# A change to a kernel

A Trainium2 kernel in raw Bass. Each change is traced through the code before it is run; then its result is given, and at the end why.

## The inputs

From the reference program:

~~~python
D_MODEL = 1024
BATCH = 1
SEQ = 128
DEPTH = 1
DEC_BATCH = 1
DEC_SEQ = 1024
PAST_LEN = 128
GRID_W = 64
CHUNK = 128
EPS = 1e-6
SSD_HEADS = 8
SSD_HEADDIM = 64
SSD_WIDTH = SSD_HEADS * SSD_HEADDIM
SSD_GROUPS = 2
SSD_STATE = 128
SSD_CONV = 5
XBC_DIM = SSD_WIDTH + 2 * SSD_GROUPS * SSD_STATE
RET_HEADS = 8
RET_KDIM = 64
RET_VDIM = 64
RET_QK_WIDTH = RET_HEADS * RET_KDIM
RET_V_WIDTH = RET_HEADS * RET_VDIM
ROPE_BASE = 10000.0
MIX_WIDTH = SSD_WIDTH + RET_V_WIDTH
PROJ_WIDTH = SSD_WIDTH + XBC_DIM + 2 * SSD_HEADS + 2 * RET_QK_WIDTH + 2 * RET_V_WIDTH
PEER_HEADS = 8
PEER_NKEYS = 128
PEER_EXPERTS = PEER_NKEYS * PEER_NKEYS
PEER_QDIM = 256
PEER_HALF = PEER_QDIM // 2
PEER_TOPK = 16
PEER_BLOCK = 128
kernel_name = 'hybrid_ssd_retention_peer_diffusion_step'
~~~

## The kernel

This version passes the check below. Parts that the changes do not touch are left out, as marked.

~~~python
from contextlib import ExitStack
import numpy as np
import concourse.bass as bass
from concourse import mybir
F32 = mybir.dt.float32
F32R = mybir.dt.float32r
U32 = mybir.dt.uint32
ALU = mybir.AluOpType
ACT = mybir.ActivationFunctionType
AXX = mybir.AxisListType.X
UPTO = 99
P = 128
D = 1024
KD = D // P
NT = 9
T = NT * P
# ... lines 17 to 20 left out
HD = 64
# ... lines 22 to 27 left out
EPS = 1e-6
NKEY = 128
# ... lines 30 to 33 left out
class Chain:
    def __init__(self, eng, sem):
        self.eng, self.sem, self.base, self.n, self.per = eng, sem, 0, 0, None
    def step(self, n):
        if isinstance(n, int) and n == 0:
            self.n = 0
            return
        if self.per is None:
            self.per = self.n
        assert self.n == self.per
        self.base, self.n = n * self.per, 0
    def link(self, ins):
        ins.then_inc(self.sem, 1)
        self.n += 1
        self.eng.wait_ge(self.sem, self.base + self.n)
# ... lines 49 to 60 left out
                if b != a + 1:
                    pool.sem_clear(range(first, a + 1))
                    first = b
def bcast_rows(row, n=P):
# ... lines 65 to 137 stand in the diff
        sems = []
# ... lines 139 to 145 stand in the diff
        ctx.callback(clear_sems, nc, sems)
        block = ctx.enter_context(nc.Block())
        H = KD // 2
        x_loaded = [sem(f"x{i}") for i in range(3)]
        @block.sync
        def _(sp):
            if v == 1:
                xv = g.x1_d.rearrange("(t p) d -> p t d", p=P)
                for i in range(3):
                    sp.dma_start(g.X[:, 3 * i:3 * i + 3], xv[:, 3 * i:3 * i + 3]).then_inc(x_loaded[i], 16)
        def tiles(eng, body):
            body(0, 0, 0)
            with eng.Fori(0, (NT - 1) // 2) as i:
                body(i * 2 + 1, 1, 1)
                body(i * 2 + 2, 0, 1)
# ... lines 161 to 168 stand in the diff
                    a = act.activation(g.hT[:, k, bass.ds(t * P, P)], g.ps[4 * s + k // 4][:, (k % 4) * P:(k % 4 + 1) * P],
                                       ACT.Identity, bias=g.shift[:, v, k, seq:seq + 1], scale=g.gain[:, v, k, seq:seq + 1])
                a.then_inc(banks_free_a, 1)
            tiles(act, body)
        @block.vector
# ... lines 174 to 188 stand in the diff
            def evac(t, s, seq):
                dve.wait_ge(turned, t + 1)
                for k in range(H, KD):
                    a = dve.tensor_scalar(g.hT[:, k, bass.ds(t * P, P)], g.ps[4 * s + k // 4][:, (k % 4) * P:(k % 4 + 1) * P],
                                          g.gain[:, v, k, seq:seq + 1], g.shift[:, v, k, seq:seq + 1], ALU.mult, ALU.add)
# ... lines 194 to 197 left out
            with dve.Fori(0, (NT - 1) // 2 - 1) as i:
# ... lines 199 to 206 left out
        def _(pe):
            pe.sem_inc(xn_free, 2)
            def body(t, s, seq):
# ... lines 210 to 212 left out
                for k in range(KD):
                    mm = pe.transpose(g.ps[4 * s + k // 4][:, (k % 4) * P:(k % 4 + 1) * P], xn[s][:, k * P:(k + 1) * P],
                                      g.ident[:])
# ... lines 216 to 224 left out
def project_in(nc, g):
    PAD = TAPS // 2
    WID = T + 4 * PAD
    LAT = P + 2 * PAD
    TG = 384
    NB = XBC // P
    NQ = 3
    with ExitStack() as ctx:
        sb = lambda n, s, d=F32: ctx.enter_context(nc.sbuf_tensor(n, s, d))
        sems = []
        sem = lambda n: new_sem(nc, ctx, f"pi_{n}", sems)
        h_hi = sb("pi_h_hi", [P, KD, T], F32R)
        wx, wx_lo = zip(*(twin(nc, ctx, f"wx{i}", [P, KD, P]) for i in range(2)))
# ... lines 238 to 240 left out
        cv = [sb(f"cv{i}", [P, T]) for i in range(2)]
# ... lines 242 to 246 left out
        small, wd_loaded, padded, chain_sem, chain_sem_v = sem("small"), sem("wd"), sem("padded"), sem("chain"), sem("chainv")
        wx_loaded, wt_loaded = [sem("wx0"), sem("wx1")], [sem("wt0"), sem("wt1")]
        block_done, banks_free, pre_ready, pre_free = sem("block"), sem("banksfree"), sem("pre"), sem("prefree")
        conv_done, acc_free, silu_done = sem("conv"), sem("accfree"), sem("silu")
        cv_stored = [sem("cvst0"), sem("cvst1")]
        dt_done, dt_copied, dt_stored = sem("dt"), sem("dtcopied"), sem("dtstored")
# ... lines 253 to 258 stand in the diff
        f = lambda ap: ap.bitcast(F32)
        ctx.callback(clear_sems, nc, sems)
        block = ctx.enter_context(nc.Block())
        def groups(eng, body):
            body(0, 0)
            with eng.Fori(0, 2) as i:
                body(i * 2 + 1, 1)
                body(i * 2 + 2, 0)
        @block.gpsimd
        def _(pool):
# ... lines 269 to 271 left out
            pool.dma_start(cw[:], g.conv_w_cols).then_inc(small, 16)
            pool.dma_start(cb[:], g.conv_b_cols).then_inc(small, 16)
            for s in range(2):
                pool.dma_start(wx[s][:], wv[:, :, 512 + s * P:512 + (s + 1) * P]).then_inc(wx_loaded[s], 16)
            pool.dma_start(wd[:], wv[:, :, 512 + XBC:REST0]).then_inc(wd_loaded, 16)
            pool.dma_start(wt[0][:], wv[:, :, 0:512]).then_inc(wt_loaded[0], 16)
            pool.dma_start(wt[1][:], wv[:, :, REST0:REST0 + 512]).then_inc(wt_loaded[1], 16)
            with pool.Fori(0, NB // 2 - 1) as i:
                for s in range(2):
                    pool.wait_ge(block_done, i * 2 + s + 1)
                    pool.dma_start(wx[s][:], wv[:, :, bass.ds(i * (2 * P) + (512 + (2 + s) * P), P)]).then_inc(wx_loaded[s], 16)
            for j in range(3):
                pool.wait_ge(group_done, j + 1)
                c = REST0 + (j + 1) * 512
# ... lines 286 to 291 stand in the diff
                sp.sem_inc(st_stored[s], 16)
            with sp.Fori(0, NB // 2) as i:
                for s in range(2):
                    sp.wait_ge(silu_done, i * 2 + s + 1)
# ... lines 296 to 306 stand in the diff
            for s in range(NQ):
                sp.wait_ge(st_stored[s], 16 * (5 * NT // NQ + 1))
        @block.tensor
        def _(pe):
            with pe.Fori(0, NB // 2) as i:
                for s in range(2):
                    pe.wait_ge(wx_lo_ready, i * 2 + s + 1)
                    pe.wait_ge(banks_free, i * 2 + s + 1)
                    for q in range(T // TG):
                        cols = slice(q * TG, (q + 1) * TG)
                        pe.wait_ge(h_lo_ready, q + 1)
                        for k in range(KD):
                            for m, (w, h) in enumerate(((wx_hi, h_hi), (wx_hi, g.hT_lo), (wx_lo, h_hi))):
                                mm = pe.matmul(g.ps[3 * s + q][:, 0:TG], w[s][:, k, :], h[:, k, cols],
# ... lines 321 to 323 left out
            for t in range(NT):
                rows = slice(t * P, (t + 1) * P)
                for k in range(KD):
                    for m, (h, w) in enumerate(((h_hi, wd_hi), (h_hi, wd_lo), (g.hT_lo, wd_hi))):
# ... lines 328 to 331 left out
            def group(grp, s):
                pe.wait_ge(wt_lo_ready, grp + 1)
                for t in range(NT):
                    rows = slice(t * P, (t + 1) * P)
                    if not (isinstance(grp, int) and t < NQ):
                        pe.wait_ge(tile_copied, grp * NT + (t - NQ + 1))
# ... lines 338 to 342 left out
                pe.wait_ge(tile_done, grp * NT + NT)
                pe.sem_inc(group_done, 1)
            groups(pe, group)
        @block.scalar
        def _(act):
            act.sem_inc(banks_free, 2)
            def split_x(n, s, i):
                act.wait_ge(wx_loaded[s], i * 16 + 16)
                act.activation(wx_hi[s][:], wx[s][:], ACT.Copy).then_inc(wx_hi_ready, 1)
# ... lines 352 to 354 left out
            for q in range(T // TG):
                cols = slice(q * TG, (q + 1) * TG)
                act.activation(h_hi[:, :, cols], g.hT[:, :, cols], ACT.Copy).then_inc(h_hi_ready, 1)
# ... lines 358 to 360 left out
            act.wait_ge(small, 32)
            def copy_in(n, s, i):
# ... lines 363 to 366 left out
                for q in range(1, T // TG):
# ... lines 368 to 371 left out
            def silu(n, s, i):
                act.wait_ge(conv_done, n + 1)
                act.wait_ge(cv_stored[s], i * 16 + 16)
                act.activation(cv[s][:, 0:P], acc[s][:, 0:P], ACT.Silu, bias=cb[:, bass.ds(n, 1)]).then_inc(chain_sem, 1)
                act.activation(cv[s][:, P:T], acc[s][:, LAT:LAT + T - P], ACT.Silu, bias=cb[:, bass.ds(n, 1)]).then_inc(chain_sem, 1)
                act.wait_ge(chain_sem, n * 2 + 2)
                act.sem_inc(silu_done, 1)
                act.sem_inc(acc_free, 1)
            with act.Fori(0, NB // 2 - 1) as i:
# ... lines 381 to 386 left out
            act.activation(wd_hi[:], wd[:], ACT.Copy).then_inc(wd_hi_ready, 1)
            split_t(0)
            silu(NB - 2, 0, NB // 2 - 1)
# ... lines 390 to 395 stand in the diff
                for t in range(NT):
                    act.wait_ge(tile_done, grp * NT + t + 1)
                    act.wait_ge(st_stored[t % NQ], grp * (16 * NT // NQ) + (t // NQ) * 16 + 16)
                    act.activation(st[t % NQ][:], g.ps[t % NQ][:], ACT.Copy).then_inc(tile_copied, 1)
            for grp in range(5):
                group(grp, grp % 2)
                if grp < 3:
                    split_t(grp + 2)
        @block.vector
        def _(dve):
            dve.sem_inc(pre_free, 2)
            dve.sem_inc(acc_free, 2)
            def rest_x(n, s):
                dve.wait_ge(wx_hi_ready, n + 1)
                dve.tensor_tensor(wx_lo[s][:], wx[s][:], f(wx_hi[s][:]), ALU.subtract).then_inc(wx_lo_ready, 1)
            def rest_t(j):
                dve.wait_ge(wt_hi_ready, j + 1)
                dve.tensor_tensor(wt_lo[j % 2][:], wt[j % 2][:], f(wt_hi[j % 2][:]), ALU.subtract).then_inc(wt_lo_ready, 1)
            for q in range(T // TG):
                cols = slice(q * TG, (q + 1) * TG)
                dve.wait_ge(h_hi_ready, q + 1)
                dve.tensor_tensor(g.hT_lo[:, :, cols], g.hT[:, :, cols], f(h_hi[:, :, cols]), ALU.subtract).then_inc(h_lo_ready, 1)
                if q < 2:
                    rest_x(q, q)
            dve.wait_ge(small, 32)
            def conv(n, s):
# ... lines 422 to 424 left out
                for tap in range(TAPS):
                    w = cw[:, bass.ds(n, 1), tap]
# ... lines 427 to 429 left out
                    else:
                        z = dve.scalar_tensor_tensor(acc[s][:], x, w, acc[s][:], ALU.mult, ALU.add)
# ... lines 432 to 435 left out
            with dve.Fori(0, NB // 2 - 1) as i:
# ... lines 437 to 440 left out
            dve.wait_ge(wd_hi_ready, 1)
            dve.tensor_tensor(wd_lo[:], wd[:], f(wd_hi[:]), ALU.subtract).then_inc(wd_lo_ready, 1)
            rest_t(0)
# ... lines 444 to 451 stand in the diff
    with ExitStack() as ctx:
        sb = lambda n, s, d=F32: ctx.enter_context(nc.sbuf_tensor(n, s, d))
        sems = []
        sem = lambda n: new_sem(nc, ctx, f"dc_{n}", sems)
# ... lines 456 to 466 left out
        def _(sp):
            for dst, src in ((x[:, 0:NT, :], g.tok_d[:, 5 * 512:].rearrange("(t p) c -> p t c", p=P)),
                             (x[:, NT, :], g.ret_logits), (bias[:], g.dt_biases), (alog[:], g.a_logs),
                             (tri[:], g.tri_d), (g.sel[:], g.sel_d), (g.mneg[:], g.mneg_d)):
                sp.dma_start(dst, src).then_inc(loaded, 16)
# ... lines 472 to 547 left out
    mm = pe.matmul(bank[:], g.ident[:], g.mneg[:, q // 2], start=True, stop=False, skip_group_check=True)
    for h in range(4):
        mm = pe.matmul(bank[:, h * P:(h + 1) * P], g.sel[:, 4 * q + h, :], g.cumT[:, bass.ds(r * P, P)],
                       start=False, stop=(h == 3), skip_group_check=True)
# ... lines 552 to 555 left out
def backward_states(nc, g):
    with ExitStack() as ctx:
        sb = lambda n, s, d=F32: ctx.enter_context(nc.sbuf_tensor(n, s, d))
        sems = []
        sem = lambda n: new_sem(nc, ctx, f"bw_{n}", sems)
# ... lines 561 to 567 left out
        small, zeroed, loaded = sem("small"), sem("zeroed"), [sem("ld0"), sem("ld1")]
# ... lines 569 to 580 left out
        def _(sp):
            sp.dma_start(rope[:], g.rope_d.rearrange("(t p) c -> p t c", p=P)).then_inc(small, 16)
            sp.dma_start(g.SB[:, NT, :], g.ssd_bwd_T).then_inc(small, 16)
            sp.dma_start(g.SBr[:, NT, :], g.ret_bwd_T).then_inc(small, 16)
# ... lines 585 to 594 left out
        def _(act):
            def copy(n, s, t, a, b):
# ... lines 597 to 602 left out
                act.dma_start(g.rec_d[bass.ds(t * P, P), :], rec[s][:]).then_inc(rec_stored[s], 16)
# ... lines 604 to 622 left out
        def _(dve):
            own = Chain(dve, chain)
            dve.wait_ge(small, 48)
# ... lines 626 to 678 left out
def forward_scan(nc, g):
    with ExitStack() as ctx:
        sb = lambda n, s, d=F32: ctx.enter_context(nc.sbuf_tensor(n, s, d))
        sems = []
        sem = lambda n: new_sem(nc, ctx, f"fw_{n}", sems)
# ... lines 684 to 702 left out
        small, loaded, x_stored = sem("small"), [sem("ld0"), sem("ld1")], [sem("xs0"), sem("xs1")]
# ... lines 704 to 719 left out
        def _(sp):
            for dst, src in ((skip[:], bcast_rows(g.skip_row)), (nw[:], bcast_rows(g.ssm_w)), (gw[:], bcast_rows(g.gn_w)),
                             (gb[:], bcast_rows(g.gn_b)), (g1[:, 0], bcast_rows(g.mod_d[0, 2 * D:3 * D])),
                             (g1[:, 1], bcast_rows(g.mod_d[1, 2 * D:3 * D])), (wo, g.w_out.rearrange("(k p) n -> p k n", p=P))):
                sp.dma_start(dst, src).then_inc(small, 16)
# ... lines 725 to 727 left out
            def load(n, s, seq, b):
# ... lines 729 to 731 left out
                for dst, src in ((zvg[s][:, 0:W_], g.tok_d[rows, 0:W_]), (zvg[s][:, W_:], g.tok_d[rows, 3 * W_:5 * W_]),
                                 (bc[s][:], g.xbc_d[4 * P:, :].rearrange("(c p) t -> p c t", p=P)[:, :, rows]),
                                 (rec[s][:], g.rec_d[rows, :]), (xt[s][:], g.x_all[rows, :])):
                    sp.dma_start(dst, src).then_inc(loaded[s], 16)
# ... lines 736 to 746 left out
        def _(pool):
            pool.wait_ge(small, 7 * 16)
            def step(n, s, seq, b):
# ... lines 750 to 753 left out
                pool.tensor_tensor(h8(xw[:]), x8, row8(g.WD, n, 0).unsqueeze(2).broadcast_to([P, HEADS, HD]), ALU.mult).then_inc(weighed, 1)
                pool.tensor_tensor(h8(vw[:]), h8(zvg[s][:, W_:2 * W_]), heads_bcast(g.WD[:, NT, 0:8]), ALU.mult).then_inc(weighed, 1)
                pool.tensor_copy(sr[:, :, 1, :], g.SBr[:, bass.ds(b, 1), :].rearrange("p o (h d) -> p (o h) d", h=HEADS)).then_inc(weighed, 1)
                pool.wait_ge(dec_ready, n * 4 + 4)
                pool.tensor_tensor(dec[:, 8:16, :], dec[:, 8:16, :],
                                   row8(g.DT, n, 1).unsqueeze(2).broadcast_to([P, HEADS, P]), ALU.mult).then_inc(d1_ready, 1)
# ... lines 760 to 764 left out
        def _(act):
            def step(n, s, seq, b):
# ... lines 767 to 785 left out
                act.activation(gate[:, 1, :], zvg[s][:, 2 * W_:], ACT.Silu).then_inc(gates_ready, 1)
                if not isinstance(n, int):
                    turn(n - 1, 1 - s)
                act.wait_ge(ms_ready, n + 1)
                act.activation(st[:], st[:], ACT.Sqrt).then_inc(root_done, 1)
            def turn(n, s):
# ... lines 792 to 796 left out
                act.dma_start(g.x1_d[bass.ds(n * P, P), :], xt[s][:]).then_inc(x_stored[s], 16)
# ... lines 798 to 800 left out
        def _(dve):
# ... lines 802 to 805 left out
            dve.wait_ge(small, 7 * 16)
            PRE = own.n
            def link(ins):
                ins.then_inc(chain, 1)
                own.n += 1
                dve.wait_ge(chain, own.base + own.n + PRE)
            def step(n, s, seq, b):
# ... lines 813 to 857 left out
                dve.sem_inc(ms_ready, 1)
# ... lines 859 to 866 left out
                dve.wait_ge(root_done, n + 1)
# ... lines 868 to 874 left out
            def mix(n, s):
                dve.wait_ge(out_done, n + 1)
                gain = lambda q: g1[:, bass.ds((n + 7) // 8, 1), q * 512:(q + 1) * 512].rearrange("p o (k c) -> p (o k) c", c=P)
                for q in range(2):
                    dve.tensor_tensor(gained[:, 4 * q:4 * q + 4, :], g.ps[6 + q][:].rearrange("p (k c) -> p k c", c=P), gain(q), ALU.mult).then_inc(mixchain, 1)
                dve.wait_ge(mixchain, n * 3 + 2)
                dve.tensor_tensor(xt[s][:].rearrange("p (k c) -> p k c", c=P), xt[s][:].rearrange("p (k c) -> p k c", c=P), gained, ALU.add).then_inc(mixchain, 1)
# ... lines 882 to 886 left out
        def _(pe):
            pe.wait_ge(small, 7 * 16)
            def step(n, s, seq, b):
# ... lines 890 to 913 left out
                for gr in range(2):
                    c = bc[s][:, 2 + gr, :]
                    cols = slice(gr * 256, (gr + 1) * 256)
# ... lines 917 to 921 left out
                for h in range(HEADS):
                    cols = slice(h * HD, (h + 1) * HD)
# ... lines 924 to 930 left out
                for h in range(HEADS):
                    cols = slice(h * HD, (h + 1) * HD)
                    mm = pe.matmul(g.ps[4][:, cols], Mr[:, h, :], zvg[s][:, W_ + h * HD:W_ + (h + 1) * HD], start=True, stop=True)
                mm.then_inc(ret_done, 1)
                for gr in range(2):
                    cols = slice(gr * 256, (gr + 1) * 256)
                    pe.matmul(g.ps[1][:, cols], rec[s][:, W_ + gr * P:W_ + (gr + 1) * P], xw[:, cols], start=True, stop=True)
                for h in range(HEADS):
                    cols = slice(h * HD, (h + 1) * HD)
# ... lines 940 to 970 left out
def score_lists(nc, g):
    CH = ((0, GT * P), (GT * P, GT * P + TE // 2), (GT * P + TE // 2, T))
    f = lambda ap: ap.bitcast(F32)
    with ExitStack() as ctx:
        sb = lambda n, s, d=F32: ctx.enter_context(nc.sbuf_tensor(n, s, d))
        sems = []
        sem = lambda n: new_sem(nc, ctx, f"sl_{n}", sems)
# ... lines 978 to 984 left out
        keys_in, w_loaded = sem("keys"), [sem("w0"), sem("w1")]
# ... lines 986 to 992 left out
        def _(sp):
            for j in range(2):
                sp.dma_start(w[j][:], g.wq_blocks[j]).then_inc(w_loaded[j], 16)
            sp.dma_start(keys, g.keys_T).then_inc(keys_in, 16)
            for j in range(2, NL):
                sp.wait_ge(q_done, 3 * (j - 1))
                sp.dma_start(w[j % 2][:], g.wq_blocks[j]).then_inc(w_loaded[j % 2], 16)
        @block.scalar
        def _(act):
            def split_w(j):
                act.wait_ge(w_loaded[j % 2], 16 * (j // 2 + 1))
# ... lines 1004 to 1087 left out
NE = NKEY
# ... lines 1089 to 1100 left out
def hidden_and_gates(nc, g):
# ... lines 1102 to 1104 left out
    with ExitStack() as ctx:
        sb = lambda n, s, d=F32: ctx.enter_context(nc.sbuf_tensor(n, s, d))
        sems = []
        sem = lambda n: new_sem(nc, ctx, f"hg_{n}", sems)
# ... lines 1109 to 1127 left out
        small, u_loaded, so_stored = sem("small"), psem("ul"), psem("so")
# ... lines 1129 to 1131 left out
        picked, row_loaded, dots_done, gelu_done, added = sem("picked"), psem("row", NU), sem("dots"), sem("gelu"), sem("added")
# ... lines 1133 to 1138 left out
        def _(sp):
            sp.dma_start(uw[0][:], g.u_T[0]).then_inc(u_loaded[0], 16)
            sp.dma_start(uw[1][:], g.u_T[1]).then_inc(u_loaded[1], 16)
            sp.dma_start(iota[:], g.iota_d).then_inc(small, 16)
            sp.sem_inc(so_stored[0], 16)
            sp.sem_inc(so_stored[1], 16)
            def store(e, b):
                sp.wait_ge(act_done, e * 2 + b + 1)
                sp.dma_start(g.s_d[bass.ds(e, 1), :, b * HALF:(b + 1) * HALF].rearrange("o p t -> p (o t)"), so[b][:]).then_inc(so_stored[b], 16)
            def load(e, s):
                sp.wait_ge(u_lo_ready, e - 1)
                sp.dma_start(uw[s][:], g.u_T[bass.ds(e, 1)].rearrange("o p k c -> p (o k) c")).then_inc(u_loaded[s], 16)
# ... lines 1151 to 1160 left out
            for b in range(2):
                sp.wait_ge(so_stored[b], 16 * (NE + 1))
        @block.scalar
        def _(act):
# ... lines 1165 to 1201 left out
            with act.Fori(0, DENSE) as d:
                for k in range(BODY):
# ... lines 1204 to 1209 left out
                    if k == 3:
                        act.wait_ge(copied, d * (2 * PER) + 2 * PER + 2 * R)
                        act.dma_start(g.gates_d.rearrange("b a t -> a b t")[:, :, bass.ds(d * P, P)], out).then_inc(g_stored, 16)
# ... lines 1213 to 1216 left out
            with act.Fori(H2 // 2 + 1, NE // 2 - 1) as j:
                plain(j * 2, 0, j)
                plain(j * 2 + 1, 1, j)
            gelu(NE - 2, 0)
            gelu(NE - 1, 1)
            act.wait_ge(g_stored, 16 * (DENSE + 1))
        @block.gpsimd
        def _(pool):
            def gather(n, table, q, i):
                pool.indirect_dma_start(rows[n % NU], None, table, bass.IndirectOffsetOnAxis(ap=g.pick[q][:, i:i + 1], axis=0)).then_inc(row_loaded[n % NU], 16)
            def low(e):
                pool.wait_ge(u_hi_ready, e + 1)
                pool.tensor_tensor(u_lo[e % 2][:], uw[e % 2][:], f(u_hi[e % 2][:]), ALU.subtract).then_inc(u_lo_ready, 1)
# ... lines 1230 to 1237 stand in the diff
                    turn = slots_between(U1, 8, H1 - 3, e)
                else:
                    turn = range(min(u_slot(e), GT * NSEL), min(u_slot(e + 1), GT * NSEL))
                for n in turn:
                    if n >= NU:
                        pool.wait_ge(dots_done, n - NU + 1)
                    gather(n, g.u_rows, n // NSEL, n % NSEL)
                if e == H2 + 3:
                    pool.wait_ge(dots_done, GT * NSEL)
                for n in slots_between(V1, H2 + 3, NE - 1, e):
# ... lines 1248 to 1253 stand in the diff
            link = own.link
            def dot(n):
                dve.wait_ge(row_loaded[n % NU], 16 * (n // NU + 1))
                z = dve.tensor_tensor_reduce(rows[n % NU], rows[n % NU], g.hrow[:, n // NSEL], 1.0, 0.0, ALU.mult, ALU.add, g.dots[:, n // NSEL, n % NSEL:n % NSEL + 1])
# ... lines 1258 to 1262 left out
            def choose(t, n, many):
                dve.tensor_copy(placef.rearrange("p h s k -> p (h s) k"), g.place[:, t])
                b4 = g.best[:, t].rearrange("p (h s) k -> p h s k", s=2)
                link(dve.tensor_tensor(cand, b4[:, :, 0, :].unsqueeze(3).broadcast_to([P, HEADS, TOPK, TOPK]),
                                       b4[:, :, 1, :].unsqueeze(2).broadcast_to([P, HEADS, TOPK, TOPK]), ALU.add))
# ... lines 1268 to 1271 left out
                dve.tensor_tensor(topv[:, t].rearrange("p (h k) -> p h k", h=HEADS), top, top[:, :, 0:1].broadcast_to([P, HEADS, TOPK]), ALU.subtract)
# ... lines 1273 to 1276 left out
                for s in range(2):
                    link(dve.tensor_tensor(hit, abf[:, s].unsqueeze(2).broadcast_to([P, NSEL, TOPK]), i16, ALU.is_equal))
                    link(dve.tensor_tensor(h4, h4, spread(s), ALU.mult))
                    link(dve.tensor_reduce(idx[:, t, s], hit, AXX, ALU.add))
                    n = dots(n, many // 4)
                return n
            dve.wait_ge(small, 16)
# ... lines 1284 to 1380 left out
def outputs(nc, g):
# ... lines 1382 to 1384 left out
    with ExitStack() as ctx:
        sb = lambda n, s, d=F32: ctx.enter_context(nc.sbuf_tensor(n, s, d))
        sems = []
        sem = lambda n: new_sem(nc, ctx, f"ou_{n}", sems)
# ... lines 1389 to 1394 left out
        g2, lnf, junk, ss = sb("g2", [P, 2, D]), sb("lnfw", [P, D]), sb("fnjunk", [P, D]), sb("fnss", [P, NT])
        rows = [g.hT[:, 4 + i, 0:D] for i in range(NU)]
        v_loaded, a_loaded, row_loaded = psem("vl"), psem("al"), psem("row", NU)
        v_hi_ready, v_lo_ready, a_ready, a_hi_ready, a_lo_ready, o_done = (
            sem(n) for n in ("vhi", "vlo", "a", "ahi", "alo", "o"))
        added, ya_done, small, ms_ready, root_done, chain, fin, stored = (
            sem(n) for n in ("added", "ya", "small", "ms", "root", "chain", "fin", "st"))
# ... lines 1402 to 1405 left out
        def _(sp):
            def loads(p, e, j):
                c0, c1 = span(p)
                for s in range(RING):
                    sp.wait_ge(o_done, p * NE + e + (s + 1))
# ... lines 1411 to 1423 left out
        def _(act):
            def ready(p, e, j, which):
                c0, c1 = span(p)
                for s in which:
                    act.wait_ge(v_loaded[s], j * 16 + (p * NE // RING + 1) * 16)
                    act.activation(v_hi[s][:], vw[s][:], ACT.Copy).then_inc(v_hi_ready, 1)
                    act.wait_ge(a_ready, p * NE + e + (s + 1))
# ... lines 1431 to 1433 left out
            for dst, src in ((x[:], g.x1_d.rearrange("(t p) d -> p t d", p=P)), (g2[:, 0], bcast_rows(g.mod_d[0, 5 * D:6 * D])),
                             (g2[:, 1], bcast_rows(g.mod_d[1, 5 * D:6 * D])), (lnf[:], bcast_rows(g.lnf))):
                act.dma_start(dst, src).then_inc(small, 16)
# ... lines 1437 to 1439 left out
            act.wait_ge(o_done, RING + NE)
# ... lines 1441 to 1445 left out
            act.wait_ge(ms_ready, 1)
            act.activation(ss[:, 0:6], ss[:, 0:6], ACT.Sqrt).then_inc(root_done, 1)
            with act.Fori(NE // RING - 2, NE // RING) as j:
                ready(1, j * RING, j, range(RING))
            act.wait_ge(ms_ready, 2)
            act.activation(ss[:, 6:9], ss[:, 6:9], ACT.Sqrt).then_inc(root_done, 1)
        @block.gpsimd
        def _(pool):
            for n in range(VA + VB):
# ... lines 1455 to 1457 left out
                pool.indirect_dma_start(rows[n % NU], None, g.v_rows, bass.IndirectOffsetOnAxis(ap=g.pick[m % 2][:, m // 2:m // 2 + 1], axis=0)).then_inc(row_loaded[n % NU], 16)
        @block.vector
        def _(dve):
            own = Chain(dve, chain)
            def add_row(n):
# ... lines 1463 to 1467 left out
                dve.scalar_tensor_tensor(g.hrow[:, q], rows[n % NU], g.coef[:, q, i:i + 1], g.hrow[:, q], ALU.mult, ALU.add).then_inc(added, 1)
# ... lines 1469 to 1477 left out
            def square(c, t, y):
                seq = min(t, 1)
# ... lines 1480 to 1482 left out
            def scale(c, t):
                dve.scalar_tensor_tensor(x[:, t], x[:, t], ss[:, c:c + 1], lnf[:], ALU.mult, ALU.mult).then_inc(fin, 1)
# ... lines 1485 to 1488 left out
            dve.wait_ge(small, 64)
            for e in range(NE):
# ... lines 1491 to 1501 left out
                if e == 108:
                    dve.sem_inc(ms_ready, 1)
                if e == 121:
                    dve.wait_ge(root_done, 1)
# ... lines 1506 to 1510 left out
            for i in range(TB):
# ... lines 1512 to 1517 left out
                own.link(dve.tensor_tensor_reduce(junk[:], x[:, t], x[:, t], 1.0 / D, EPS, ALU.mult, ALU.add, ss[:, 6 + i:7 + i]))
            dve.sem_inc(ms_ready, 1)
            dve.wait_ge(root_done, 2)
            own.link(dve.reciprocal(ss[:, 6:9], ss[:, 6:9]))
# ... lines 1522 to 1524 left out
        def _(pe):
            pe.sem_inc(o_done, RING)
            def products(p, e, first=False, last=False):
                for s in range(RING):
                    pe.wait_ge(v_lo_ready, p * NE + e + (s + 1))
                    pe.wait_ge(a_lo_ready, p * NE + e + (s + 1))
                    begin, end = first and s == 0, last and s == RING - 1
                    for t in range(TA if p == 0 else TB):
                        rows_ = slice(t * P, (t + 1) * P)
                        if p == 1 and begin:
                            pe.wait_ge(ya_done, 2 * t + 2)
                        for i, (aa, v) in enumerate(((a_hi, v_hi), (a_hi, v_lo), (a_lo, v_hi))):
# ... lines 1537 to 1540 left out
            for p in range(2):
                products(p, 0, True)
                with pe.Fori(1, NE // RING - 1) as j:
                    products(p, j * RING)
                products(p, NE - RING, last=True)
def program(nc, g, ctx):
    sb = lambda n, s, d=F32: ctx.enter_context(nc.sbuf_tensor(n, s, d))
# ... lines 1548 to 1553 stand in the diff
        norm_transpose(nc, g, 0)
    project_in(nc, g)
    with ExitStack() as mixer:
        sb = lambda n, s, d=F32: mixer.enter_context(nc.sbuf_tensor(n, s, d))
# ... lines 1558 to 1564 left out
    with nc.sbuf_tensor("X1", [P, NT, D], F32) as g.X:
        norm_transpose(nc, g, 1)
    with nc.sbuf_tensor("hrow", [P, GT, D], F32) as g.hrow:
        spare = lambda i: g.hT[:, i, D:T]
        g.pick = [spare(q).bitcast(U32) for q in range(GT)]
        g.gate01 = [spare(2 + q) for q in range(GT)]
        g.dots, g.coef = g.hT[:, 4:6, D:T], g.hT[:, 6:8, D:T]
# ... lines 1572 to 1580 left out
def rope_tables():
    nf = HD // 4
    inv = np.float32(10000.0) ** (-np.arange(nf, dtype=np.float32) / np.float32(nf))
    t = np.arange(T - P)
    out = np.zeros((T, 2, 48), np.float32)
    out[:, :, 0:32] = 1.0
    for half, pos in enumerate((t // 64, t % 64)):
        ang = (pos.astype(np.float32)[:, None] * inv[None, :]).astype(np.float32)
        out[P:, half, 0:16] = out[P:, half, 16:32] = np.cos(ang.astype(np.float64))
        out[P:, half, 32:48] = np.sin(ang.astype(np.float64))
    return np.concatenate([out[:, :, 0:32].reshape(T, 64), out[:, :, 32:].reshape(T, 32)], 1)
def kernel(**inputs):
    import concourse.bacc as bacc
    from concourse.bass_utils import run_bass_kernel_spmd
    A = {k: np.asarray(v) for k, v in inputs.items()}
    f = np.ascontiguousarray
    rows = lambda a: f(np.broadcast_to(a, (P,) + a.shape))
    tok = np.arange(P)
# ... lines 1599 to 1605 stand in the diff
        "ident_d": np.eye(P, dtype=np.float32),
        "w_in": A["w_in"][0],
        "conv_w_cols": f(A["conv_w"][0].reshape(TAPS, XBC // P, P).transpose(2, 1, 0)),
        "conv_b_cols": f(A["conv_b"][0].reshape(XBC // P, P).T),
        "dt_biases": rows(np.concatenate([A["dt_bias_f"][0], A["dt_bias_b"][0]])),
        "a_logs": rows(np.concatenate([A["a_log_f"][0], A["a_log_b"][0]])),
        "ret_logits": rows(np.concatenate([A["ret_logit_f"][0], A["ret_logit_b"][0]])),
        "tri_d": f(np.stack([tok[:, None] <= tok[None], tok[:, None] >= tok[None], tok[:, None] >= 0 * tok[None]], 1).astype(np.float32)),
        "sel_d": f(np.broadcast_to(np.eye(16, dtype=np.float32)[:, :, None], (16, 16, P))),
        "mneg_d": f(np.tile(np.stack([np.where(tok[None] < tok[:, None], NEG, 0), np.where(tok[None] >= tok[:, None], NEG, 0)], 1)
                            .astype(np.float32), (1, 1, 4))),
        "rope_d": rope_tables(),
        "ssd_fwd_T": f(A["state_ssd_fwd"][0, 0].transpose(2, 0, 1).reshape(P, W_)),
        "ssd_bwd_T": f(A["state_ssd_bwd"][0, 0].transpose(2, 0, 1).reshape(P, W_)),
        "ret_fwd_T": f(A["state_ret_fwd"][0, 0].transpose(2, 0, 1).reshape(HD, W_)),
        "ret_bwd_T": f(A["state_ret_bwd"][0, 0].transpose(2, 0, 1).reshape(HD, W_)),
        "skip_row": f(np.repeat(A["d_skip"][0], HD)),
        "ssm_w": A["ssm_norm_w"][0],
        "gn_w": A["ret_gn_w"][0],
        "gn_b": A["ret_gn_b"][0],
        "w_out": A["w_out"][0],
        "peer_wq": A["peer_wq"][0],
        "keys_T": f(A["peer_keys"][0].reshape(2 * HEADS, NKEY, P).transpose(2, 0, 1)),
        "iota_d": f(np.broadcast_to(np.arange(P, dtype=np.float32), (P, P))),
        "u_T": f(A["peer_u"][0].reshape(NKEY, NKEY, KD, P).transpose(1, 3, 2, 0)),
        "peer_v": A["peer_v"][0].reshape(NKEY, NKEY, D),
        "u_rows": A["peer_u"][0],
        "lnf": A["lnf_w"],
# ... lines 1634 to 1640 left out
    for name, shape in scratch.items():
# ... lines 1642 to 1645 left out
    for name, shape in outs.items():
# ... lines 1647 to 1653 left out
~~~

## The check

Each version is built for the chip and then run in the instruction-level simulator with its race detector on. The run must end, and the outputs must be finite and agree with the reference within bounds. A version can fail by a data race, a semaphore race, a deadlock, NaN or inf, wrong values, a read of memory that it has not written, or a refusal by the build. The simulator fills memory that was never written with NaN and refuses most reads of bytes that still belong to an earlier tile.

## Change 1, to the kernel above

~~~diff
--- before.py
+++ after.py
@@ -65,73 +65,72 @@
     return bass.AP(tensor=row.tensor, offset=row.offset, ap=[[0, n]] + list(row.ap)[-1:])
 def modulation(nc, g):
     GW = 512
-    NG = 6 * D // GW
+    NG = 2 * D // GW
     with ExitStack() as ctx:
         sb = lambda n, s, d=F32: ctx.enter_context(nc.sbuf_tensor(n, s, d))
         sems = []
         sem = lambda n: new_sem(nc, ctx, n, sems)
         cT, cs = sb("cT", [P, KD, 2]), sb("cs", [P, KD, 2])
-        wm = [sb(f"wm{i}", [P, KD, GW]) for i in range(3)]
-        bm, row = sb("bmod", [2, 6 * D]), sb("modrow", [2, 6 * D])
-        lnc = sb("lnc", [P, 2, KD, 2])
-        small, x_loaded, row_stored = sem("mod_small"), sem("mod_x"), sem("mod_stored")
-        w_loaded = [sem(f"mod_w{i}") for i in range(3)]
+        wm = [sb(f"wm{i}", [P, KD, GW]) for i in range(NG)]
+        bm, row = sb("bmod", [2, 2 * D]), sb("modrow", [2, 2 * D])
+        lnc, junk = sb("lnc", [P, KD, 2]), sb("modjunk", [P, D])
+        small = sem("mod_small")
+        w_loaded, x_loaded = [sem(f"mod_w{i}") for i in range(NG)], [sem(f"mod_x{i}") for i in range(3)]
         silu_done, group_done, row_done = sem("mod_silu"), sem("mod_group"), sem("mod_row")
-        cols_done, chain_sem = sem("mod_cols"), sem("mod_chain")
+        cols_done, chain_sem, ms_ready, root_done = sem("mod_cols"), sem("mod_chain"), sem("mod_ms"), sem("mod_root")
         wv = g.w_mod.rearrange("(k p) n -> p k n", p=P)
         ctx.callback(clear_sems, nc, sems)
         block = ctx.enter_context(nc.Block())
         @block.sync
         def _(sp):
-            for dst, src in ((cT[:], g.c_cols), (bm[:], g.b_mod2), (lnc[:], g.ln_cols), (g.ident[:], g.ident_d)):
+            for dst, src in ((cT[:], g.c_cols), (bm[:], g.b_mod2[:, 0:2 * D]), (lnc[:], g.ln_cols[:, 0]), (g.ident[:], g.ident_d)):
                 sp.dma_start(dst, src).then_inc(small, 16)
-            for n in range(3):
+            for n in range(NG):
                 sp.dma_start(wm[n][:], wv[:, :, n * GW:(n + 1) * GW]).then_inc(w_loaded[n], 16)
-            with sp.Fori(1, NG // 3) as i:
-                for s in range(3):
-                    sp.wait_ge(group_done, i * 3 + (s - 2))
-                    sp.dma_start(wm[s][:], wv[:, :, bass.ds(i * (3 * GW) + s * GW, GW)]).then_inc(w_loaded[s], 16)
-            sp.dma_start(g.X[:], g.x_all.rearrange("(t p) d -> p t d", p=P)).then_inc(x_loaded, 16)
-            sp.wait_ge(row_done, NG + 3)
-            sp.dma_start(g.mod_d, row[:]).then_inc(row_stored, 16)
-            sp.wait_ge(row_stored, 16)
-            sp.wait_ge(x_loaded, 16)
         @block.scalar
         def _(act):
+            xv = g.x_all.rearrange("(t p) d -> p t d", p=P)
+            for i in range(3):
+                act.dma_start(g.X[:, 3 * i:3 * i + 3], xv[:, 3 * i:3 * i + 3]).then_inc(x_loaded[i], 16)
             act.wait_ge(small, 64)
             act.activation(cs[:], cT[:], ACT.Silu).then_inc(silu_done, 1)
+            act.wait_ge(ms_ready, 1)
+            act.activation(g.rs0, g.rs0, ACT.Sqrt).then_inc(root_done, 1)
         @block.tensor
         def _(pe):
             pe.wait_ge(silu_done, 1)
-            with pe.Fori(0, NG // 3) as i:
-                for s in range(3):
-                    pe.wait_ge(w_loaded[s], i * 16 + 16)
-                    pe.wait_ge(row_done, i * 3 + s + 1)
-                    for k in range(KD):
-                        mm = pe.matmul(g.ps[s][0:2, :], cs[:, k, :], wm[s][:, k, :], start=(k == 0), stop=(k == KD - 1))
-                    mm.then_inc(group_done, 1)
-            pe.wait_ge(row_done, NG + 3)
-            for v, col in enumerate((0, 1, 3, 4)):
+            for n in range(NG):
+                pe.wait_ge(w_loaded[n], 16)
+                for k in range(KD):
+                    mm = pe.matmul(g.ps[n][0:2, :], cs[:, k, :], wm[n][:, k, :], start=(k == 0), stop=(k == KD - 1))
+                mm.then_inc(group_done, 1)
+            pe.wait_ge(row_done, NG)
+            for v in range(2):
                 for k in range(KD):
                     c = (v * KD + k) * 2
-                    mm = pe.matmul(g.ps[3][:, c:c + 2], row[0:2, col * D + k * P:col * D + (k + 1) * P],
+                    mm = pe.matmul(g.ps[NG][:, c:c + 2], row[0:2, v * D + k * P:v * D + (k + 1) * P],
                                    g.ident[0:2, 0:2], start=True, stop=True)
             mm.then_inc(cols_done, 1)
         @block.vector
         def _(dve):
             own = Chain(dve, chain_sem)
-            dve.sem_inc(row_done, 3)
+            for t in range(NT):
+                if t % 3 == 0:
+                    dve.wait_ge(x_loaded[t // 3], 16)
+                own.link(dve.tensor_tensor_reduce(junk[:], g.X[:, t, :], g.X[:, t, :], 1.0, 0.0, ALU.mult, ALU.add, g.rs0[:, t:t + 1]))
+            own.link(dve.tensor_scalar(g.rs0, g.rs0, 1.0 / D, EPS, ALU.mult, ALU.add))
+            dve.sem_inc(ms_ready, 1)
             dve.wait_ge(small, 64)
-            with dve.Fori(0, NG // 3) as i:
-                for s in range(3):
-                    dve.wait_ge(group_done, i * 3 + s + 1)
-                    cols = bass.ds(i * (3 * GW) + s * GW, GW)
-                    dve.tensor_tensor(row[:, cols], g.ps[s][0:2, :], bm[:, cols], ALU.add).then_inc(row_done, 1)
+            for n in range(NG):
+                dve.wait_ge(group_done, n + 1)
+                cols = slice(n * GW, (n + 1) * GW)
+                dve.tensor_tensor(row[:, cols], g.ps[n][0:2, :], bm[:, cols], ALU.add).then_inc(row_done, 1)
+            dve.wait_ge(root_done, 1)
+            own.link(dve.reciprocal(g.rs0, g.rs0))
             dve.wait_ge(cols_done, 1)
-            m = g.ps[3][:, 0:4 * KD * 2].rearrange("p (v k s) -> p v k s", v=4, k=KD)
-            for v in range(2):
-                own.link(dve.tensor_copy(g.shift[:, v], m[:, 2 * v]))
-                own.link(dve.scalar_tensor_tensor(g.gain[:, v], m[:, 2 * v + 1], 1.0, lnc[:, v], ALU.add, ALU.mult))
+            m = g.ps[NG][:, 0:2 * KD * 2].rearrange("p (v k s) -> p v k s", v=2, k=KD)
+            own.link(dve.tensor_copy(g.shift[:, 0], m[:, 0]))
+            own.link(dve.scalar_tensor_tensor(g.gain[:, 0], m[:, 1], 1.0, lnc[:], ALU.add, ALU.mult))
 def norm_transpose(nc, g, v):
     with ExitStack() as ctx:
         sb = lambda n, s, d=F32: ctx.enter_context(nc.sbuf_tensor(n, s, d))
@@ -139,7 +138,8 @@
         sem = lambda n: new_sem(nc, ctx, f"nt{v}_{n}", sems)
         xn = [sb(f"xn{v}{i}", [P, D]) for i in range(2)]
         junk = sb(f"ntjunk{v}", [P, D])
-        ss, rs = sb(f"ntss{v}", [P, NT]), sb(f"ntrs{v}", [P, NT])
+        ss = sb(f"ntss{v}", [P, NT])
+        rs = g.rs0 if v == 0 else sb(f"ntrs{v}", [P, NT])[:]
         chain_sem, ms_ready, root_done, rstd_ready = sem("chain"), sem("ms"), sem("root"), sem("rstd")
         xn_ready, xn_free, turned, banks_free_a, banks_free_v = (
             sem("xn"), sem("xnfree"), sem("turned"), sem("bfa"), sem("bfv"))
@@ -161,8 +161,9 @@
         @block.scalar
         def _(act):
             act.sem_inc(banks_free_a, 2)
-            act.wait_ge(ms_ready, 1)
-            act.activation(rs[:], ss[:], ACT.Sqrt).then_inc(root_done, 1)
+            if v == 1:
+                act.wait_ge(ms_ready, 1)
+                act.activation(rs[:], ss[:], ACT.Sqrt).then_inc(root_done, 1)
             def body(t, s, seq):
                 act.wait_ge(turned, t + 1)
                 for k in range(H):
@@ -174,15 +175,16 @@
         def _(dve):
             own = Chain(dve, chain_sem)
             dve.sem_inc(banks_free_v, 2)
-            for t in range(NT):
-                if v == 1 and t % 3 == 0:
-                    dve.wait_ge(x_loaded[t // 3], 16)
-                own.link(dve.tensor_tensor_reduce(junk[:], g.X[:, t, :], g.X[:, t, :], 1.0, 0.0, ALU.mult, ALU.add,
-                                                  ss[:, t:t + 1]))
-            own.link(dve.tensor_scalar(ss[:], ss[:], 1.0 / D, EPS, ALU.mult, ALU.add))
-            dve.sem_inc(ms_ready, 1)
-            dve.wait_ge(root_done, 1)
-            own.link(dve.reciprocal(rs[:], rs[:]))
+            if v == 1:
+                for t in range(NT):
+                    if t % 3 == 0:
+                        dve.wait_ge(x_loaded[t // 3], 16)
+                    own.link(dve.tensor_tensor_reduce(junk[:], g.X[:, t, :], g.X[:, t, :], 1.0, 0.0, ALU.mult, ALU.add,
+                                                      ss[:, t:t + 1]))
+                own.link(dve.tensor_scalar(ss[:], ss[:], 1.0 / D, EPS, ALU.mult, ALU.add))
+                dve.sem_inc(ms_ready, 1)
+                dve.wait_ge(root_done, 1)
+                own.link(dve.reciprocal(rs[:], rs[:]))
             def scale(t, s):
                 dve.wait_ge(xn_free, t + 1)
                 dve.tensor_scalar(xn[s][:], g.X[:, t, :], rs[:, bass.ds(t, 1)], None, ALU.mult).then_inc(xn_ready, 1)
@@ -253,6 +255,10 @@
         tile_done, tile_copied, group_done = sem("tile"), sem("tilecopied"), sem("group")
         st_stored = [sem(f"st{i}") for i in range(NQ)]
         wv = g.w_in.rearrange("(k p) n -> p k n", p=P)
+        wm, cb2 = [sb(f"wmr{i}", [P, D]) for i in range(2)], sb("cboth", [P, 2, D])
+        col, bcol, lnc = sb("modcol", [P, 4, KD, 2]), sb("bmodcol", [P, 4, KD, 2]), sb("lnc2", [P, KD, 2])
+        mod_small, mod_silu, wm_loaded, mod_done, mod_all, mod_stored, mod_chain = (
+            sem("msmall"), sem("msilu"), [sem("wm0"), sem("wm1")], sem("mdone"), sem("mall"), sem("mstored"), sem("mchain"))
         h_hi_ready, h_lo_ready = sem("hhi"), sem("hlo")
         wx_hi_ready, wx_lo_ready, wd_hi_ready, wd_lo_ready, wt_hi_ready, wt_lo_ready = (
             sem(n) for n in ("wxhi", "wxlo", "wdhi", "wdlo", "wthi", "wtlo"))
@@ -286,6 +292,10 @@
                 pool.dma_start(wt[j % 2][:], wv[:, :, c:c + 512]).then_inc(wt_loaded[j % 2], 16)
         @block.sync
         def _(sp):
+            for seq in range(2):
+                sp.dma_start(cb2[:, seq], bcast_rows(g.c_rows[seq])).then_inc(mod_small, 16)
+            sp.dma_start(bcol[:], g.b_mod_cols).then_inc(mod_small, 16)
+            sp.dma_start(lnc[:], g.ln_cols[:, 1]).then_inc(mod_small, 16)
             for s in range(2):
                 sp.sem_inc(cv_stored[s], 16)
             for s in range(NQ):
@@ -296,11 +306,23 @@
                     sp.dma_start(g.xbc_d[bass.ds(i * (2 * P) + s * P, P), :], cv[s][:]).then_inc(cv_stored[s], 16)
             sp.wait_ge(dt_copied, 1)
             sp.dma_start(g.tok_d[:, 5 * 512:].rearrange("(t p) c -> p t c", p=P), dts[:]).then_inc(dt_stored, 16)
-            def store(grp, s):
+            def load_mod(n):
+                if n >= 2:
+                    sp.wait_ge(mod_done, 2 * (n - 1))
+                sp.dma_start(wm[n % 2][:], g.w_modT[n]).then_inc(wm_loaded[n % 2], 16)
+            load_mod(0)
+            load_mod(1)
+            for grp in range(5):
                 for t in range(NT):
+                    if 2 <= grp * NT + t < 4 * KD:
+                        load_mod(grp * NT + t)
                     sp.wait_ge(tile_copied, grp * NT + t + 1)
                     sp.dma_start(g.tok_d[t * P:(t + 1) * P, bass.ds(grp * 512, 512)], st[t % NQ][:]).then_inc(st_stored[t % NQ], 16)
-            groups(sp, store)
+            sp.wait_ge(mod_all, 1)
+            for part, c in ((0, 2), (3, 5)):
+                for seq in range(2):
+                    sp.dma_start(g.mod_d[seq, c * D:(c + 1) * D].rearrange("(k p o) -> p k o", p=P, o=1), col[:, part, :, seq:seq + 1], allow_slow_non_contiguous=True).then_inc(mod_stored, 16)
+            sp.wait_ge(mod_stored, 64)
             for s in range(2):
                 sp.wait_ge(cv_stored[s], 16 * (NB // 2 + 1))
             sp.wait_ge(dt_stored, 16)
@@ -390,6 +412,8 @@
             copy_in(NB - 1, 1, NB // 2 - 1)
             split_t(1)
             silu(NB - 1, 1, NB // 2 - 1)
+            act.wait_ge(mod_small, 64)
+            act.activation(cb2[:], cb2[:], ACT.Silu).then_inc(mod_silu, 1)
             act.wait_ge(dt_done, 1)
             act.activation(dts[:], g.ps[6][:, 0:16 * NT].rearrange("p (t c) -> p t c", t=NT), ACT.Copy).then_inc(dt_copied, 1)
             def group(grp, s):
@@ -444,8 +468,23 @@
             conv(NB - 2, 0)
             rest_t(1)
             conv(NB - 1, 1)
-            for j in range(2, 5):
-                rest_t(j)
+            own = Chain(dve, mod_chain)
+            dve.wait_ge(mod_silu, 1)
+            for j in range(2, 6):
+                for n in range((j - 2) * KD, (j - 1) * KD):
+                    dve.wait_ge(wm_loaded[n % 2], 16 * (n // 2 + 1))
+                    if n >= 1:
+                        dve.wait_ge(mod_done, 2 * n - 1)
+                    for seq, junk in enumerate((wx[0][:].rearrange("p k c -> p (k c)"), wm[n % 2][:])):
+                        dve.tensor_tensor_reduce(junk, wm[n % 2][:], cb2[:, seq], 1.0, 0.0, ALU.mult, ALU.add,
+                                                 col[:, n // KD, n % KD, seq:seq + 1]).then_inc(mod_done, 1)
+                if j < 5:
+                    rest_t(j)
+            dve.wait_ge(mod_done, 8 * KD)
+            own.link(dve.tensor_tensor(col[:], col[:], bcol[:], ALU.add))
+            own.link(dve.tensor_copy(g.shift[:, 1], col[:, 1]))
+            own.link(dve.scalar_tensor_tensor(g.gain[:, 1], col[:, 2], 1.0, lnc[:], ALU.add, ALU.mult))
+            dve.sem_inc(mod_all, 1)
 NR = NT + 1
 RSC = HD ** -0.5
 def decay_terms(nc, g):
@@ -1230,8 +1269,6 @@
             low(0)
             low(1)
             for e in range(NE):
-                if e + 2 < NE:
-                    low(e + 2)
                 if e == 8:
                     pool.wait_ge(picked, 1)
                 if e < H1:
@@ -1248,6 +1285,8 @@
                     if n >= NU:
                         pool.wait_ge(added, n - NU + 1)
                     gather(n, g.v_rows, n % 2, n // 2)
+                if e + 2 < NE:
+                    low(e + 2)
         @block.vector
         def _(dve):
             own = Chain(dve, chain)
@@ -1548,6 +1587,7 @@
     g.ps = [ctx.enter_context(nc.psum_tensor(f"ps{i}", [P, 512], F32)) for i in range(8)]
     g.ident = sb("ident", [P, P])
     g.gain, g.shift = sb("gain", [P, 2, KD, 2]), sb("shift", [P, 2, KD, 2])
+    g.rs0 = sb("rs0", [P, 16])[:, 0:NT]
     g.hT, g.hT_lo = twin(nc, ctx, "hT", [P, KD, T])
     with nc.sbuf_tensor("X0", [P, NT, D], F32) as g.X:
         modulation(nc, g)
@@ -1599,7 +1639,10 @@
     arrays = {
         "x_all": f(np.concatenate([A["x_prompt"][0], A["x_sample"][0]], 0)),
         "c_cols": f(np.stack([A["c_ctx"], A["c"][0]], 1).reshape(KD, P, 2).transpose(1, 0, 2)),
-        "w_mod": A["w_mod"][0],
+        "w_mod": f(A["w_mod"][0][:, 0:2 * D]),
+        "w_modT": f(np.stack([A["w_mod"][0][:, i * D:(i + 1) * D].T for i in (2, 3, 4, 5)]).reshape(4 * KD, P, D)),
+        "b_mod_cols": f(np.broadcast_to(A["b_mod"][0][2 * D:].reshape(4, KD, P).transpose(2, 0, 1)[..., None], (P, 4, KD, 2))),
+        "c_rows": f(np.stack([A["c_ctx"], A["c"][0]])),
         "b_mod2": f(np.broadcast_to(A["b_mod"][0], (2, 6 * D))),
         "ln_cols": f(np.broadcast_to(np.stack([A["ln1_w"][0], A["ln2_w"][0]]).reshape(2, KD, P).transpose(2, 0, 1)[..., None],
                                      (P, 2, KD, 2))),
~~~

### Trace

**Step 1, the hunks.**
- `modulation`: NG becomes 4. `wm` becomes four slots, `bm`/`row` shrink to [2, 2048], and `lnc` and `junk` change. X loads move to the scalar queue on three semaphores. Squares, `ms_ready`, Sqrt, `root_done` and reciprocal enter on `g.rs0`. Banks are 0–3 plus 4.
- `norm_transpose`: `rs` is `g.rs0` for v=0, and the statistics run only for v=1.
- `project_in`: `wm`, `cb2`, `col`, `bcol`, `lnc` and eight semaphores are added. The sync queue loads them, streams `w_modT` and stores `mod_d`. Scalar takes Silu of `cb2`. Vector runs 64 dot products between the `rest_t` calls.
- `hidden_and_gates`: `low(e + 2)` moves to the end of the iteration.
- `program` and `kernel`: `rs0`, a narrower `w_mod`, and new arrays.

**Step 2, modulation, vector and scalar.** Does every X read follow its load? At t = 0, 3, 6 `dve.wait_ge(x_loaded[t // 3], 16)` covers tiles 0–2, 3–5 and 6–8, one DMA per semaphore, waited at the full 16. Each reduce is linked, so `junk` and the `rs0` columns are ordered. `rs0` has nine columns and all nine are written before `tensor_scalar`. `ms_ready` is raised after that link's wait; scalar takes Sqrt in place and raises `root_done`; the vector engine waits for it before `reciprocal`. Scalar reaches Sqrt after `small` 64 and Silu, neither of which needs vector work, so there is no cycle.

**Step 3, modulation, tensor.** For n=0..3, `w_loaded[n]` is waited at 16, bank n is written, and `group_done` reaches n+1. Vector reads bank n and raises `row_done`. No bank is reused, so dropping the initial `row_done` credit of 3 loses no protection: the old `NG + 3` becomes `NG`, and the vector's `sem_inc(row_done, 3)` is gone too. The final products write `ps[4]`, columns (v*8+k)*2, up to 31. `m` views 32 columns as v=2, k=8, s=2, which matches. `ident` and `cT` are covered by `silu_done` behind `small` 64. Reading bank n while the tensor engine writes n+1 uses different banks, as the Trainium skill's PSUM page demands of two engines. `scalar_tensor_tensor` has one PSUM input.

**Step 4, end of that block.** The sync waits were removed. Every DMA semaphore still has a full wait elsewhere: `small` (scalar, vector), `w_loaded` (tensor), `x_loaded` (vector). Nothing is in flight when semaphores are cleared. Space: 64 KiB `wm` + 16 KiB + 4 KiB replaces 48 + 48 KiB, so it falls.

**Step 5, norm_transpose v=0.** Is a wait left without its increment? Scalar's `ms_ready` wait and vector's `root_done` wait are both under `v == 1` with their increments. `rs[:, bass.ds(t, 1)]` slices an access pattern of nine columns written in the previous block. Left-out lines 194–206 are not judged.

**Step 6, space in project_in.** Growth is 2·4096 + 8192 + 256 + 256 + 64 = 16,960 bytes. Left-out lines hide some tensors and `twin`; separate storage for both halves would already exceed the partition (hT 72 + h_hi 36 + wx 24 + wt 96 KiB = 228), so the halves must share bytes. An estimate on that reading: hT and h_hi 73,728; wx with hi 16,384; wt with hi 65,536; wd 1,024; padded rows about 9,280; acc about 9,248; cv 9,216; st 6,144; dts and conv constants 768; ident, gain, shift, rs0 832. That is 192,160, and 209,120 with the growth, against about 212,800. It fits by about 3.7 KB, with sizes in lines 238–246 assumed. This is the least closed place.

**Step 7, the mod stream.** Vector at n: `wm_loaded[n % 2] >= 16 * (n // 2 + 1)`; n=0 and 1 need 16, n=2 needs 32, n=31 needs 256. Sync's `load_mod(n)` waits for `mod_done >= 2 * (n - 1)`: n=2 waits for 2, both reduces of n=0; n=31 waits for 60, through n=29. So a slot is never refilled while being read or while serving as junk, and two loads never share a semaphore in flight. The index `grp * NT + t` runs over 2..31, so all 32 load. The final wait `8 * KD` = 64 equals 32·2.

**Step 8, junk targets.** First reduce: junk is `wx[0]`. Who still uses those bytes, `wx_lo[0]` included if shared? Its last block is 6. `conv(NB - 2, 0)` consumes the scalar's copy of block 6's products, so the tensor reads are finished, and the split was waited through `wx_hi_ready`. Pool's last load into slot 0 precedes that split. Consecutive writes to `wx[0]`: n waits for `mod_done >= 2 * n - 1`, which is the first reduce of n-1 completed. Second reduce: junk is `wm[n % 2]` itself, in place, while the first reduce of the same n only reads it. A later in-order vector instruction writing what an earlier one read is a write after read; the vector page's warning concerns reads after writes, and it says a next op not held starts early but behind the earlier one's stream. fp32 with two inputs uses no 2-port mode, so elements advance in order. No stale value results.

**Step 9, deadlock among vector, sync, scalar and tensor.** Vector takes n=0..7, then `rest_t(2)`. Loads 2..8 sit at group 0, t=2..8; group 0 and 1 weights were prepared by `rest_t(0)` and `rest_t(1)`. `rest_t(2)` needs scalar's split after group 0, whose tile 8 needs the store of tile 5, behind `load_mod(5)` at `mod_done` 8: met. n=8..15 lie in group 0 t=8 and group 1 t=0..6, needing no `rest_t(3)`. n=16..23 reach group 2 t=5, needing `rest_t(2)`, done. n=24..31 reach group 3 t=4, needing `rest_t(3)`, done after n=15. At `rest_t(4)`, scalar has to finish group 2, whose last tile needs the store at index 23, behind `load_mod(23)` at 44, n=21 done: met. `load_mod(26)` wants 50, n=24, which vector reaches after `rest_t(4)`; scalar's group 2 needs only stores through index 23. No cycle. At the start, `mod_silu` needs only the sync's first four DMAs and silu of block 7.

**Step 10, values.** `w_modT[n]` row p is output (n//8+2)*1024 + (n%8)*128 + p, transposed, dotted with silu(c) rows in the same ctx/c order. `col` parts 0..3 are modulation 2..5: shift from part 1 (3), gain from part 2 (4), stores (0→2), (3→5). The printed readers take 2D:3D and 5D:6D only. `bcol` and `lnc` are covered by `mod_small` 64 through `mod_silu`. The links order the `col` update, and `mod_all` follows. The four stores of [128, 8, 1] match "(k p o) -> p k o" and are waited at 64.

**Step 11, low(e+2) moved.** All lows still run: 0, 1, then e+2 to 127. Could pool wait on `picked`, `dots_done` or `added` while their producer needs `low(e + 2)`? The vector loop, lines 1284–1380, is left out, so this cannot be settled; gathers themselves now come earlier. The order of `u_lo` against loads is unchanged, as `u_lo_ready` counts the same.

**Step 12, weighing.** No printed line gives a fault. Residual risks are the partition total and the unseen vector schedule beside the moved `low`. The riskiest new access is the junk write into `wx[0]`, closed by `conv(NB - 2, 0)` for earlier users and by `dve.wait_ge(mod_done, 2 * n - 1)` for itself. The forecast is a pass.

Verdict before the run: it passes the check (chance of passing: 77 in 100).

### Result

The version passed the check. It also gave the right result on a Trainium2 chip.

## Why change 1 passed

A near version failed with a data race:

~~~text
RaceCondition: Single-core race (core 0)
WRITE(wx0) without proper synchronization with prior op WRITE(wx0) which is DVE instruction #126, but this WRITE is only synchronized with DVE instructions through #125.
Prior Instruction I-2312 : DVE TENSOR_TENSOR_REDUCE wait:S[pi_wm0]>=16 out=[dt.float32@wx0_set:[[1024, 128], [1, 1024]], dt.float32@modcol_set:[[64, 128], [1, 1]]] in=[dt.float32@wmr0_set:[[1024, 128], [1, 1024]], dt.float32@cboth_set:[[2048, 128], [1, 1024]], 0, 1] isa_opcode=174 verify=True op_name=TENSOR_TENSOR_REDUCE rd1_en=True subdim=0 shape=CustomDveShape.TTSS imm2=0.0 row=1 perf_max=0 stateful=False 
[cut]
~~~

From that version to this one:

~~~diff
--- before.py
+++ after.py
@@ -474,6 +474,8 @@
                 for n in range((j - 2) * KD, (j - 1) * KD):
                     dve.wait_ge(wm_loaded[n % 2], 16 * (n // 2 + 1))
-                    for seq in range(2):
-                        dve.tensor_tensor_reduce(wx[0][:].rearrange("p k c -> p (k c)"), wm[n % 2][:], cb2[:, seq], 1.0, 0.0, ALU.mult, ALU.add,
+                    if n >= 1:
+                        dve.wait_ge(mod_done, 2 * n - 1)
+                    for seq, junk in enumerate((wx[0][:].rearrange("p k c -> p (k c)"), wm[n % 2][:])):
+                        dve.tensor_tensor_reduce(junk, wm[n % 2][:], cb2[:, seq], 1.0, 0.0, ALU.mult, ALU.add,
                                                  col[:, n // KD, n % KD, seq:seq + 1]).then_inc(mod_done, 1)
                 if j < 5:
~~~

The riskiest place is the scratch output of the 64 reduces on the vector engine. Only the `col` results matter, yet each reduce also writes a full row of junk.

In the near version both reduces of every n wrote `wx[0]`. The message names the prior write as I-2312, DVE #126, waiting on `S[pi_wm0]>=16`, reading `wmr0_set` and writing `wx0_set`: the first reduce of n=0. The later write was synchronized only through #125. The later instruction is cut off; likely it is the second reduce of n=0, next in that loop and aimed at the same bytes.

The rule comes from the message: on the vector engine, two writes of the same bytes need a completion wait or an explicit drain between them. The Trainium skill's VectorE page likewise says the drain is no data-visibility fence, though its measurements concern reads after writes.

Here `enumerate((wx[0]..., wm[n % 2][:]))` sends the second reduce's junk elsewhere. Before the next write of `wx[0]`, `dve.wait_ge(mod_done, 2 * n - 1)` requires the first reduce of n-1: 1 for n=1, 61 for n=31. The in-place junk in `wm` is safe from refill because `load_mod(n)` waits for `2 * (n - 1)`, both reduces of n-2.

The checker accepted the remaining write after read in `wm`, and the chip gave the right result.

The trace in hindsight. The forecast was right. Step 8 decided it: it separated the two junk targets and found the wait for the first reduce of n-1.

Step 8 is false in one place: "it says a next op not held starts early but behind the earlier one's stream". The VectorE page says only that such an op "starts earlier"; the rest was a guess.

Recounted, the other numbers stand: 209,120 bytes, 256 for n=31, the 60 for `load_mod(31)`. Step 6 rested on unseen sizes and shared `twin` bytes; the pass shows that the tensors fit. Step 11 left the moved `low(e + 2)` open behind left-out lines; the pass shows that it did not deadlock.

To carry over. When consecutive reduces on one engine share a throwaway output, treat that output as a real write: check that a completion wait or an explicit drain separates each pair of writes to the same bytes, and that a junk target doubling as a load slot is released before its refill.
